# Transformer block with stick-breaking and differential attention and a feed-forward layer

A Trainium2 kernel in Tile, and a series of changes to it. Each change is traced through the code, then its result is given.

The kernel normalises 512 tokens, turns them into `xT_h`/`xT_l` behind 16 meta columns, and runs eight stick-breaking heads, then eight differential heads, then the output projection and a gated feed-forward layer. Most fp32 matmul operands are split into a high and a low `F32R` part, and `mm3` sums three products in PSUM; many weight products use a seven-product block scheme. A stick-breaking head takes softplus of its scores on ScalarE and VectorE, sums it from the right with `tensor_tensor_scan`, and applies `Exp`; `attn_out` then turns the weights on TensorE and VectorE and multiplies them by the values. Head generators yield so that the next head's projection units run between their steps. Tags with one to four slots, and dependencies tracked between writers and readers of each tile, order the engines.

## The inputs

The reference program's inputs, by name, type and shape:

~~~text
x: float32 [1, 512, 1024]
meta: float32 [16, 1024]
norm_mix_g: float32 [1, 1024]
w_in: float32 [1, 1024, 6144]
w_gate: float32 [1, 1024, 2048]
b_gate: float32 [1, 2048]
lam_q1: float32 [1, 64]
lam_k1: float32 [1, 64]
lam_q2: float32 [1, 64]
lam_k2: float32 [1, 64]
subln_g: float32 [1, 128]
w_br_sb: float32 [1, 1024, 1024]
w_br_df: float32 [1, 1024, 1024]
w_out: float32 [1, 1024, 1024]
norm_ffn_g: float32 [1, 1024]
w_ffn_gate: float32 [1, 1024, 2816]
w_ffn_up: float32 [1, 1024, 2816]
w_ffn_down: float32 [1, 2816, 1024]
norm_final_g: float32 [1024]
~~~

## The kernel

This version passes the check below. Parts that the changes do not touch are left out, as marked.

~~~python
import math
from contextlib import ExitStack
import concourse.bass as bass
import concourse.tile as tile
from concourse import mybir
from concourse.masks import make_identity
from concourse._compat import with_exitstack
F32 = mybir.dt.float32
F32R = mybir.dt.float32r
BF16 = mybir.dt.bfloat16
AF = mybir.ActivationFunctionType
ALU = mybir.AluOpType
AX = mybir.AxisListType
P = 128
D = 1024
SEQ = 512
NM = 16
L = NM + SEQ
KT = D // P
HL = L // 2
XP = 576
NH = 8
NQ = SEQ // P
DFF = 2816
NFF = DFF // P
EPS = 1e-6
LAM_INIT = 0.8 - 0.6 * math.exp(-0.3 * 0)
SB_SCALE = 128 ** -0.5
DF_SCALE = 0.125
BIG = 1.0e30
EVAC = 150
WARM = 7, 3, 5, 4, 1
STAGE, READY, START = 5, 3, 4
SEVEN = 2
RATE = (1, 2), (1, 2)
@with_exitstack
def block_kernel(ctx: ExitStack, tc: tile.TileContext, x, meta, norm_mix_g, w_in, w_gate, b_gate,
# ... lines 38 to 40 left out
    PSUM = bass.MemoryType.PSUM
    w_in, w_gate, w_br_sb, w_br_df, w_out = (w[0].rearrange("(kt p) c -> p kt c", p=P) for w in (w_in, w_gate, w_br_sb, w_br_df, w_out))
    w_fg, w_fu, w_fd = (w[0].rearrange("(kt p) c -> p kt c", p=P) for w in (w_ffn_gate, w_ffn_up, w_ffn_down))
    const = ctx.enter_context(tc.tile_pool(name="const", bufs=1))
    wpool = ctx.enter_context(tc.tile_pool(name="wpool", bufs=4))
    xtp = ctx.enter_context(tc.tile_pool(name="xtp", bufs=1))
    small = ctx.enter_context(tc.tile_pool(name="small", bufs=4))
    ps_z = ctx.enter_context(tc.tile_pool(name="ps_z", bufs=2, space=PSUM))
    ps_mm = ctx.enter_context(tc.tile_pool(name="ps_mm", bufs=4, space=PSUM))
    def mm_tile():
        return ps_mm.tile([P, 512], F32, tag="mm", name="mm")
    def tr_tile():
        return ps_mm.tile([P, 512], F32, tag="mm", name="tr")
    def z_tile():
        return ps_z.tile([P, 2, 512], F32, tag="z", name="z")
    def use_table(name):
        tc.keep_in_program_order(nc.scalar.preload_act_table_set(name))
    LN_EXP = "natural_log_exp_and_others"
    use_table(LN_EXP)
    cast = {}
    def split(hi, lo, src, lo_eng=None, hi_copy=None):
        cast["last"] = (hi_copy or nc.scalar.copy)(hi, src)
        (lo_eng or nc.vector).tensor_tensor(lo, src, hi.bitcast(F32), op=ALU.subtract)
    stream = []
    def cols(key, view, c0):
        stream.append((key, view, c0, P, 0, KT))
    def rows(key, view, c0, k0):
        stream.append((key, view, c0, 512, k0, k0 + 2))
# ... lines 69 to 91 left out
    sums_dram = ctx.enter_context(tc.tile_pool(name="sums_dram", bufs=1, space=bass.MemoryType.DRAM))
    o_sum = {(n, k0): sums_dram.tile([P, 2, 512], F32, name=f"o{n}_{k0}") for n in ("s1", "s2", "s3", "s4") for k0 in (0, 2)}
    OUT = (("a11", "b11", 0), ("s1", "t1", 2), ("s2", "t2", 0), ("s4", "b22", 2), ("s3", "t3", 0), ("a12", "b21", 1),
# ... lines 95 to 106 left out
    NK = NFF // 2
    DK = range(0, NK, 2)
    w_sum = {(n, k0): sums_dram.tile([P, 2, 512], F32, name=f"d{n}_{k0}") for n in ("s1", "s2", "s3", "s4") for k0 in DK}
    raw_at = {"a11": (0, 0), "a12": (NK, 0), "a21": (0, 512), "a22": (NK, 512)}
    DOWN = (("a11", "b11", 0), ("a12", "b21", 1), ("s1", "t1", 2), ("s2", "t2", 0), ("s4", "b22", 2), ("s3", "t3", 0),
# ... lines 112 to 119 left out
    def summed_in(dst, src, add):
        kw = dict(accum_op=ALU.add, max_dma_last_dim=2048) if add else {}
        paced = mybir.DependencyInfo(mybir.DependencyClass.Sync, mybir.DependencyReason.DATA)
        tc.add_manual_dep(nc.gpsimd.dma_start(dst, src, **kw).ins, cast["last"].ins.name, paced)
    def sum_jobs(raw, kept, ks):
        return [lambda to=to, of=of, k0=k0, i=i: summed_in(kept(to, k0), (raw if of[0] == "a" else kept)(of, k0), i > 3)
                for i, (to, of) in enumerate((("s1", "a21"), ("s2", "a11"), ("s3", "a21"), ("s4", "a12"),
                                              ("s1", "a22"), ("s3", "a11"), ("s2", "s1"), ("s4", "s2")))
                for k0 in ks]
    def raw_down(w, k0):
        k, c0 = raw_at[w]
        return w_fd[:, k + k0:k + min(k0 + 2, NK), c0:c0 + 512]
    def raw_out(w, k0):
        k, c0 = out_at[w]
        return w_out[:, k + k0:k + k0 + 2, c0:c0 + 512]
    background = sum_jobs(raw_out, lambda w, k0: o_sum[w, k0], (0, 2)) + sum_jobs(raw_down, lambda w, k0: w_sum[w, k0][:, 0:min(2, NK - k0)], DK)
    ticks = [0]
    def tick(num=1, den=2):
        ticks[0] += 1
        if background and ticks[0] * num // den > (ticks[0] - 1) * num // den:
            background.pop(0)()
# ... lines 141 to 147 left out
    def sevens(key):
        return key[0] == "sb" and key[1] >= SEVEN
    def stage_one():
# ... lines 151 to 156 left out
        if key[0] == "fu" and key[1] > 1:
            if "w" not in fpools:
                return False
            st = fpools["w"].tile([P, KT, P], F32, tag="wsu", bufs=2, name="wsu")
        elif sevens(key) and key[2] == 1:
            st = fpools["a"].tile([P, KT, P], F32, tag="wsu", name="wsu")
        else:
# ... lines 164 to 166 left out
            elif slot < 0:
                st = wpool.tile([P, 1024 // cw, cw], F32, tag="wst", bufs=3, name="wst")[:, 0:k1 - k0]
# ... lines 169 to 174 left out
    def stage(upto):
        while len(staged) < upto and stage_one():
            pass
    def parts(n):
        k, _, _, cw, k0, k1 = stream[n]
        loaded[k] = tuple(wpool.tile([P, 1024 // cw, cw], F32R, tag=t, name=t)[:, 0:k1 - k0] for t in ("wh", "wl"))
        return loaded[k]
    def generic(n):
        wh, wl = parts(n)
        split(wh, wl, staged[n], nc.gpsimd if n < 3 else None)
    K1, K2 = slice(0, 4), slice(4, 8)
    def chunk():
        return tuple(wpool.tile([P, KT, P], F32R, tag=t, name=t) for t in ("wh", "wl"))
    def c1(f, g, u, pool, bufs):
        wh, wl = chunk()
        split(wh, wl, g)
        ops[f, "a11"], ops[f, "a12"] = (wh[:, K1], wl[:, K1]), (wh[:, K2], wl[:, K2])
    def c2(f, g, u, pool, bufs):
        s = pool.tile([P, KT, P], F32, tag="s21", bufs=bufs, name="s21")
        first = nc.vector.tensor_tensor(s[:, K2], u[:, K1], u[:, K2], op=ALU.add)
        if f in (2, 3):
            behind = mybir.DependencyInfo(mybir.DependencyClass.Sync, mybir.DependencyReason.DATA)
            tc.add_manual_dep(first.ins, cast["hn" if f == 2 else "bf"].ins.name, behind)
# ... lines 198 to 202 left out
    def c3(f, g, u, pool, bufs):
        nc.vector.tensor_tensor(u[:, K1], g[:, K1], u[:, K1], op=ALU.add)
        wh, wl = chunk()
        split(wh, wl, u)
        ops[f, "s3"], ops[f, "a22"] = (wh[:, K1], wl[:, K1]), (wh[:, K2], wl[:, K2])
    def c4(f, g, u, pool, bufs):
        s = ops[f, "s"]
        nc.vector.tensor_tensor(g[:, K2], s[:, K1], g[:, K2], op=ALU.add)
        wh, wl = chunk()
        split(wh[:, K1], wl[:, K1], g[:, K2])
        ops[f, "s4"] = wh[:, K1], wl[:, K1]
# ... lines 214 to 233 left out
    def weights(key):
# ... lines 235 to 240 left out
        return loaded[key]
    def mm3(ps, pairs, start=True, stop=True, skip=False):
        n = len(pairs)
        for i, (ah, al, bh, bl) in enumerate(pairs):
            nc.tensor.matmul(ps, lhsT=ah, rhs=bh, start=(start and i == 0), stop=False, skip_group_check=skip)
            nc.tensor.matmul(ps, lhsT=ah, rhs=bl, start=False, stop=False, skip_group_check=skip)
            nc.tensor.matmul(ps, lhsT=al, rhs=bh, start=False, stop=(stop and i == n - 1), skip_group_check=skip)
    def proj(ps, w, act, tok, ks=(0, KT)):
        (wh, wl), (ah, al) = w, act
        mm3(ps, [(wh[:, k], wl[:, k], ah[:, k, tok], al[:, k, tok]) for k in range(*ks)], ks[0] == 0, ks[1] == KT)
# ... lines 251 to 261 left out
        def first():
            cell["ps"] = mm_tile()
            proj(cell["ps"], weights(key), act, tok, (0, 4))
        def second():
            proj(cell["ps"], weights(key), act, tok, (4, KT))
            with tc.high_priority(offset=EVAC):
                evac(cell["ps"])
        return [first, second]
    xv = x[0].rearrange("(t p) d -> p t d", p=P)
    xtp.tile([P, 48], F32, name="pad_x")
    xT_h = xtp.tile([P, KT, XP], F32R, tag="xT_h", name="xT_h")
    xT_l = xtp.tile([P, KT, XP], F32R, tag="xT_l", name="xT_l")
    xT = (xT_h, xT_l)
    ydram = ctx.enter_context(tc.tile_pool(name="ydram", bufs=1, space=bass.MemoryType.DRAM))
    y_count, y_out = [0], []
    tA = xtp.tile([P, 2, 2, 4, HL], F32R, tag="y_sb", name="tA")
    y_part = {n: [ydram.tile([P, SEQ], F32, name=f"{n}_{f}") for f in range(KT)] for n in ("y_sb", "y_df")}
    mid = ExitStack()
    opool = mid.enter_context(tc.tile_pool(name="opool", bufs=2))
    def gate_tile(br):
        return opool.tile([P, XP], F32, tag=f"sg{br}", name="sg")[:, 0:SEQ]
    xs = opool.tile([P, NQ, D], F32, tag="y_df", name="xs", bufs=1)
    prow = opool.tile([33, P], F32, tag="sg1", name="prow")
    mt = opool.tile([P, P], F32, tag="sg1", name="mt")
# ... lines 286 to 290 left out
    stage(2)
    for t in range(2, NQ):
        nc.sync.dma_start(xs[:, t], xv[:, t])
    stage(4)
    nc.sync.dma_start(prow[8:16], norm_ffn_g[0].rearrange("(r c) -> r c", c=P))
    nc.sync.dma_start(prow[16:32], b_gate[0].rearrange("(r c) -> r c", c=P))
    nc.sync.dma_start(prow[32:33], subln_g)
    ident = const.tile([P, P], F32, name="ident")
    make_identity(nc, ident)
    dist = const.tile([P, L], F32, name="dist")
    ones_r = const.tile([P, P], F32R, name="ones_r")
    eps_t = const.tile([P, 1], F32, name="eps_t")
    pcol = const.tile([P, 33], F32, name="pcol")
    g_mix, g_ffn, bg = pcol[:, 0:8], pcol[:, 8:16], pcol[:, 16:32]
    def rstd(ss, n=1, scale=1.0 / D, more=None):
        v, r, u = (small.tile([P, n], F32, tag=f"rs_{c}{n}", name="rs", bufs=2 if n == 1 else 1) for c in "vru")
        nc.scalar.activation(r, ss, AF.Ln, scale=scale, bias=eps_t if more is None else more)
        nc.vector.tensor_scalar(v, ss, scale, EPS if more is None else more, op0=ALU.mult, op1=ALU.add)
        nc.scalar.activation(r, r, AF.Exp, scale=-0.5)
# ... lines 310 to 322 left out
    QT = slice(NM, L)
    ALL = slice(0, SEQ)
    att = ExitStack()
    ap_ = att.enter_context(tc.tile_pool(name="att", bufs=1))
    fpools["a"] = ap_
    onesf = ap_.tile([P, P], F32, tag="w3", name="onesf")
    v_s = ap_.tile([P, P], F32, name="v_s")
    nc.gpsimd.memset(v_s, 0.0)
    a_s = ap_.tile([P, 256], F32, name="a_s")
    nc.gpsimd.memset(a_s, 0.0)
    resets = ap_.tile([P, L], F32, tag="bias", name="resets")
    def kv_units(key, evac):
        def unit(hf):
            s = slice(hf * HL, (hf + 1) * HL)
            ps = mm_tile()
            proj(ps[:, 0:HL], weights(key), xT, s)
            with tc.high_priority(offset=EVAC):
                evac(ps[:, 0:HL], s)
        return [lambda: unit(0), lambda: unit(1)]
    def product(f, w, t, ps, start):
        (wh, wl), (th, tl) = ops[f, w], t
        mm3(ps, [(wh[:, k], wl[:, k], th[:, k], tl[:, k]) for k in range(4)], start, True, True)
    H1, H2 = slice(0, HL), slice(HL, L)
    xsum = {}
    def seven_units(f, vT, k_neg):
        e, qq = [], []
        def pair():
            return opool.tile([P, 2, HL], F32, tag="sg1", name="qq")
        def run(w, t, i, start):
            prepare(prep_at[{"a": c1, "s": c2}[w[0]] if w in ("a11", "a12", "s1", "s2") else c4 if w == "s4" else c3, f] + READY)
            product(f, w, xsum[t], e[i], start)
        def u1():
            e.extend(mm_tile()[:, 0:HL] for _ in range(3))
            qq.extend((pair(), pair()))
            run("a11", "b11", 0, True)
            run("a12", "b21", 1, True)
            with tc.high_priority(offset=EVAC):
                nc.scalar.copy(qq[0][:, 0], e[0])
                nc.vector.tensor_tensor(vT[:, H1], e[1], qq[0][:, 0], op=ALU.add)
        def u2():
            run("s2", "t2", 0, False)
            with tc.high_priority(offset=EVAC):
                nc.scalar.copy(qq[0][:, 1], e[0])
            run("s1", "t1", 2, True)
        def u3():
            run("s3", "t3", 0, False)
            with tc.high_priority(offset=EVAC):
                nc.scalar.copy(qq[1][:, 0], e[0])
                nc.vector.scalar_tensor_tensor(qq[1][:, 1], e[2], -1.0, qq[1][:, 0], op0=ALU.mult, op1=ALU.subtract)
                k_neg(qq[1][:, 1], H2, 1.0)
# ... lines 373 to 380 left out
    def kv_all(br, h, k_evac, d):
        vu, turn = v_units((br, h, 2), d)
        if sevens((br, h, 1)):
            return seven_units((br, h), d["vT"], k_evac), turn
        return kv_units((br, h, 1), lambda ps, s: k_evac(ps, s, 1.0)) + vu, turn
    tB = {}
    def sum_units():
# ... lines 388 to 394 left out
        def steps(ks):
            f = {n: opool.tile([P, 2, HL], F32, tag=f"sg{i % 2}", name="f_" + n) for i, n in enumerate(("t1", "t2", "t3", "t4"))}
            def whole(n, b):
                k, s = half[b]
                k = slice(k.start + ks.start, k.start + ks.stop)
                nc.vector.tensor_tensor(f[n], xT_h[:, k, s].bitcast(F32), xT_l[:, k, s].bitcast(F32), op=add)
            def cut(n, scale=1.0):
                th, tl = (v[:, ks] for v in xsum[n])
                nc.scalar.activation(th, f[n], AF.Copy, scale=scale)
                nc.vector.scalar_tensor_tensor(tl, f[n], scale, th.bitcast(F32), op0=ALU.mult, op1=sub)
            def s1():
                whole("t1", "b11")
                whole("t3", "b12")
                nc.vector.tensor_tensor(f["t1"], f["t1"], f["t3"], op=sub)
                whole("t2", "b22")
                nc.vector.tensor_tensor(f["t3"], f["t2"], f["t3"], op=sub)
                nc.vector.tensor_tensor(f["t2"], f["t1"], f["t2"], op=add)
            def s2():
                whole("t4", "b21")
                nc.vector.tensor_tensor(f["t4"], f["t2"], f["t4"], op=sub)
                cut("t2", -1.0)
                for n in ("t1", "t3", "t4"):
                    cut(n)
            return s1, s2
        return [u for ks in (slice(0, 2), slice(2, 4)) for u in steps(ks)]
    def v_units(key, d):
        vT = d["vT"] = ap_.tile([P, L], F32, tag="vT", bufs=1, name="vT")
        def turn():
            vf = ap_.tile([P, 2, P], F32, tag="vf", bufs=2, name="vf")
            vh = ap_.tile([P, 3, P], F32R, tag="vh", bufs=2, name="vh")
            vl = ap_.tile([P, 3, P], F32R, tag="vl", bufs=2, name="vl")
            pt, p5 = tr_tile(), tr_tile()
            for j in range(4):
                nc.tensor.transpose(pt[:, j * P:(j + 1) * P], vT[:, j * P:(j + 1) * P], ident)
            pv = pt.rearrange("p (j c) -> p j c", c=P)
            nc.scalar.copy(vh, pv[:, 0:3])
            nc.vector.tensor_tensor(vl, pv[:, 0:3], vh.bitcast(F32), op=ALU.subtract)
            nc.scalar.copy(vf[:, 0], pt[:, 3 * P:4 * P])
            nc.scalar.copy(v_s.rearrange("p (t q) -> p t q", q=32)[:, :, 32 - NM:32],
                           vT[:, NM:L].rearrange("p (t q) -> p t q", q=P)[:, :, P - NM:P])
            nc.tensor.transpose(p5[:, 0:P], v_s, ident)
            nc.scalar.copy(vf[:, 1], p5[:, 0:P])
            d["v"] = (vf, vh, vl)
        return kv_units(key, lambda ps, s: nc.scalar.copy(vT[:, s], ps)), turn
    def attn_out(blocks, d, lo_rows, banks):
        qn = P - lo_rows
        off = (0, 512, 896)
        a_h = ap_.tile([P, 1152], F32R, tag="a_h", name="a_h")
        a_l = ap_.tile([P, 1152], F32R, tag="a_l", name="a_l")
        a_f = ap_.tile([P, P], F32, tag="a_f", name="a_f")
        def turn(j, pt):
            n = 512 - j * P
            for t in range(j, NQ):
                nc.tensor.transpose(pt[:, (t - j) * P:(t - j + 1) * P], blocks(t, j * P, (j + 1) * P), ident)
            if j == 2:
                nc.tensor.transpose(pt[:, 384:512], blocks(3, 3 * P, 4 * P), ident)
            c = slice(off[j], off[j] + n)
            nc.scalar.copy(a_h[:, c], pt[:, 0:n])
            nc.vector.tensor_tensor(a_l[:, c], pt[:, 0:n], a_h[:, c].bitcast(F32), op=ALU.subtract)
        def turn_first():
            for j, pt in enumerate(banks(2)):
                turn(j, pt)
            for t in range(NQ):
                b = blocks(t, (t + 1) * P - 32 + NM, (t + 1) * P + NM)
                for i in range(qn // 32):
                    nc.vector.transpose(a_s[32 * t:32 * t + 32, t * qn + 32 * i:t * qn + 32 * i + 32],
                                        b[lo_rows + 32 * i:lo_rows + 32 * i + 32])
        def turn_rest():
            p2 = banks(1)[0]
            turn(2, p2)
            nc.scalar.copy(a_f, p2[:, 384:512])
        def weighted():
            vf, vh, vl = d["v"]
            ps = z_tile()[:, 0]
            for j in range(3):
                n = 512 - j * P
                mm3(ps[:, j * P:512], [(vh[:, j], vl[:, j], a_h[:, off[j]:off[j] + n], a_l[:, off[j]:off[j] + n])], j == 0, False)
            nc.tensor.matmul(ps[:, 3 * P:512], lhsT=vf[:, 0], rhs=a_f, start=False, stop=False)
            nc.tensor.matmul(ps.rearrange("p (t q) -> p t q", q=P)[:, :, lo_rows:P], lhsT=vf[:, 1],
                             rhs=a_s[:, 0:4 * qn], start=False, stop=True)
            return ps
        return turn_first, turn_rest, weighted
    def sb_units(h):
        d = {}
        qh = ap_.tile([P, SEQ], F32R, tag="qh", name="qh")
        ql = ap_.tile([P, SEQ], F32R, tag="ql", name="ql")
        kh = ap_.tile([P, L], F32R, tag="kh", name="kh")
        kl = ap_.tile([P, L], F32R, tag="kl", name="kl")
        d["q"], d["k"] = (qh, ql), (kh, kl)
        def q_evac(ps):
            nc.scalar.activation(qh, ps, AF.Copy, scale=SB_SCALE)
            nc.vector.scalar_tensor_tensor(ql, ps, SB_SCALE, qh.bitcast(F32), op0=ALU.mult, op1=ALU.subtract)
        def k_evac(ps, s, scale):
            nc.scalar.activation(kh[:, s], ps, AF.Copy, scale=scale)
            nc.vector.scalar_tensor_tensor(kl[:, s], ps, scale, kh[:, s].bitcast(F32), op0=ALU.mult, op1=ALU.subtract)
        kv, turn = kv_all("sb", h, k_evac, d)
        q = halves(("sb", h, 0), xT, QT, q_evac, h == 0)
        return d, q + kv if h < SEVEN else kv[0:3] + q + kv[3:], turn
    def sb_head(h, d, o_h, o_l):
        qh, ql = d["q"]
        kh, kl = d["k"]
        zA, zB = z_tile(), z_tile()
        def score(o, t, k0, k1):
            q = slice(t * P, (t + 1) * P)
            mm3(o, [(qh[:, q], ql[:, q], kh[:, k0:k1], kl[:, k0:k1])])
        score(zA[:, 0, 0:256], 0, 0, 256)
        score(zA[:, 0, 144:416], 1, 0, 272)
        score(zA[:, 1, 0:416], 2, 0, 416)
        score(zB[:, 0, 0:HL], 3, 0, HL)
        score(zB[:, 1, 0:HL], 3, HL, L)
        res = []
        for z, n in ((zA, 416), (zB, HL)):
            zz = z[:, :, 0:n]
            e = ap_.tile([P, 2, n], F32, tag=("w2" if n == 416 else "w1"), name="e")
            s = ap_.tile([P, 2, n], F32, tag=("w3" if n == 416 else "w0"), name="s")
            nc.scalar.activation(e, zz, AF.Abs)
            nc.scalar.activation(e, e, AF.Exp, scale=-1.0)
            nc.scalar.activation(e, e, AF.Ln, bias=1.0)
            nc.vector.scalar_tensor_tensor(s, zz, 0.0, e, op0=ALU.max, op1=ALU.add)
            sf = s.rearrange("p a b -> p (a b)")
            for a, b in (((0, 144), (144, 416), (416, 816)) if n == 416 else ((0, L),)):
                f = sf[:, a:b][:, ::-1]
                nc.vector.tensor_tensor_scan(f, resets[:, L - (b - a):][:, ::-1], f, BIG, op0=ALU.mult, op1=ALU.add)
            nc.vector.tensor_tensor(s, zz, s, op=ALU.subtract)
            nc.scalar.activation(s, s, AF.Exp)
            res.append(sf)
        base = ((0, 0), (0, 144), (0, 416), (1, 0))
        zs = []
        def banks(n):
            if n == 1:
                return [zs[0][:, 1]]
            zs.extend((z_tile(), z_tile()))
            return [z[:, 0] for z in zs]
        t1, t2, av = attn_out(lambda t, k0, k1: res[base[t][0]][:, base[t][1] + k0:base[t][1] + k1], d, 96, banks)
        yield 4 if h + 1 < SEVEN else 5
        t1()
        yield 1
        t2()
        yield 1
        ps = av()
        nc.scalar.copy(o_h, ps)
        nc.vector.tensor_tensor(o_l, ps, o_h.bitcast(F32), op=ALU.subtract)
    def df_units(h):
        d = {}
        hs = (slice(0, 64), slice(64, 128))
        if h % 2:
            both = opool.tile([P, 4 * L + 2 * SEQ], F32R, tag="y_df", name="dqk", bufs=1)
            q = [both[:, 4 * L + c * SEQ:4 * L + (c + 1) * SEQ] for c in range(2)]
            k = [both[:, 2 * c * L:2 * (c + 1) * L].rearrange("p (a l) -> p a l", a=2) for c in range(2)]
        else:
            q = [ap_.tile([P, SEQ], F32R, tag=("qh", "ql")[c], name=f"dq{c}") for c in range(2)]
            k = [ap_.tile([P, 2, L], F32R, tag=("kh", "kl")[c], name=f"dk{c}") for c in range(2)]
        d["q"], d["k"] = q, k
        def q_evac(ps):
            for c in range(2):
                a, b = hs[c], hs[1 - c]
                nc.scalar.activation(q[c][a], ps[a], AF.Copy, scale=DF_SCALE)
                nc.vector.scalar_tensor_tensor(q[c][b], ps[a], DF_SCALE, q[c][a].bitcast(F32),
                                               op0=ALU.mult, op1=ALU.subtract)
        def k_evac(ps, s, scale):
            for c in range(2):
# ... lines 556 to 559 left out
                if s.stop == L:
                    nc.gpsimd.dma_start(k[c][hs[1 - c]].bitcast(F32), k[c][a].bitcast(F32))
        kv, turn = kv_all("df", h, k_evac, d)
        return d, halves(("df", h, 0), xT, QT, q_evac) + kv, turn
    late = []
    def df_head(h, d, o_h, o_l):
        q, k = d["q"], d["k"]
        bias = ap_.tile([P, L], F32, tag="bias", name="bias")
        nc.gpsimd.tensor_scalar(bias, dist, -(2.0 ** -(h + 1)), None, op0=ALU.mult)
        mx = small.tile([P, NQ, 2], F32, tag="mx", name="mx", bufs=2)
        ls = small.tile([P, NQ, 2], F32, tag="ls", name="ls", bufs=2)
        prs = [ap_.tile([P, 2, 144 + t * P], F32, tag=f"w{t}", name="pr") for t in range(NQ)]
        def score(o, t, c, k0, k1):
            qs = slice(t * P, (t + 1) * P)
            nc.tensor.matmul(o, lhsT=q[c][:, qs], rhs=k[c][:, 0, k0:k1], start=True, stop=False)
            nc.tensor.matmul(o, lhsT=q[c][:, qs], rhs=k[c][:, 1, k0:k1], start=False, stop=True)
        def biased(t, c, zz, po, bb):
            nc.vector.tensor_tensor_reduce(po, zz, bb, scale=1.0, scalar=-3.0e38, op0=ALU.add, op1=ALU.max,
                                           accum_out=mx[:, t, c:c + 1])
        def scores(t):
            n = 144 + t * P
            z = z_tile()
            for c in range(2):
                score(z[:, c, 0:max(n, 256)], t, c, 0, max(n, 256))
            for c in range(2):
                biased(t, c, z[:, c, 0:n], prs[t][:, c], bias[:, L - n:L])
            maps(t)
        def scores3(c):
            two = lambda v: v.rearrange("p (a b) -> p a b", a=2)
            z = z_tile()
            for hf in range(2):
                score(z[:, hf, 0:HL], 3, c, hf * HL, (hf + 1) * HL)
            biased(3, c, z[:, :, 0:HL], two(prs[3][:, c]), two(bias))
        def maps(t):
            pr = prs[t]
            nm = small.tile([P, 2], F32, tag="nm", name="nm")
            nc.vector.tensor_scalar(nm, mx[:, t], -1.0, None, op0=ALU.mult)
            for c in range(2):
                nc.scalar.activation(pr[:, c], pr[:, c], AF.Exp, bias=nm[:, c:c + 1], accum_out=ls[:, t, c:c + 1])
            with tc.high_priority(offset=EVAC):
                rc = small.tile([P, 2], F32, tag="rc", name="rc")
                nc.vector.reciprocal(rc, ls[:, t])
                nc.vector.tensor_tensor(rc, rc, cn, op=ALU.mult)
                nc.vector.tensor_scalar(pr[:, 0], pr[:, 0], rc[:, 0:1], None, op0=ALU.mult)
                nc.vector.scalar_tensor_tensor(pr[:, 0], pr[:, 1], rc[:, 1:2], pr[:, 0], op0=ALU.mult, op1=ALU.add)
# ... lines 605 to 612 left out
        yield 1
        scores3(1)
        maps(3)
        t1, t2, av = attn_out(lambda t, k0, k1: prs[t][:, 0, k0:k1], d, 64, lambda n: [tr_tile() for _ in range(n)])
        yield 3 if h < NH - 1 else 2
        t1()
        yield 1
        t2()
        yield 1
        ps = av()
        of = ap_.tile([P, SEQ], F32, tag="of", name="of")
        sq = ap_.tile([P, SEQ], F32, tag="sq", name="sq")
        sqh = ap_.tile([P, SEQ], F32R, tag="a_h", name="sqh")
        sql = ap_.tile([P, SEQ], F32R, tag="a_l", name="sql")
        nc.scalar.copy(of, ps)
        eng = nc.gpsimd if h < NH - 1 else nc.vector
        eng.tensor_tensor(sq, of, of, op=ALU.mult)
        split(sqh, sql, sq, lo_eng=eng)
        def norm():
            pv = tr_tile()
            nc.tensor.matmul(pv, lhsT=ones_r, rhs=sql, start=True, stop=False)
            nc.tensor.matmul(pv, lhsT=ones_r, rhs=sqh, start=False, stop=True)
            nc.scalar.activation(sq, pv, AF.Ln, bias=eps_c)
            nc.scalar.activation(sq, sq, AF.Exp, scale=-0.5)
            nc.vector.scalar_tensor_tensor(sq, pv, var_max, sq, op0=ALU.is_le, op1=ALU.mult)
# ... lines 638 to 641 left out
    def y_units(name, i, o):
        def unit(fs):
            wh, wl = weights((name, i))
            for f in fs:
                ps = mm_tile()
                cs = slice(f % 4 * P, (f % 4 + 1) * P)
                mm3(ps, [(wh[:, k, cs], wl[:, k, cs], o[0][:, k], o[1][:, k]) for k in range(2)])
                if y_out:
                    ys = y_out[0][:, y_count[0] % KT]
                elif y_count[0] % 2:
                    ys = ap_.tile([P, SEQ], F32, tag="ys", bufs=2, name="ys")
                else:
                    ys = gate_tile(0)
                y_count[0] += 1
                nc.scalar.copy(ys, ps)
                if i < 2:
                    nc.gpsimd.dma_start(y_part[name][f], ys)
                else:
                    nc.gpsimd.dma_start(y_part[name][f], ys, accum_op=ALU.add)
        f0 = i % 2 * 4
        return [lambda: unit((f0, f0 + 1)), lambda: unit((f0 + 2, f0 + 3))]
    def gate(br, f, dst, func):
        def evac(ps):
            nc.scalar.activation(dst, ps, func, bias=bg[:, br * 8 + f:br * 8 + f + 1])
        return halves(("gate", br, f), xT, QT, evac)
    g_part = [ydram.tile([P, SEQ], F32, name=f"g_{br}") for br in range(2)]
    def gate_out(br):
        g = gate_tile(0)
        first, second = gate(br, 0, g, AF.Identity)
        def rest():
            second()
            nc.gpsimd.dma_start(g_part[br], g)
        return [first, rest]
    g_sub = const.tile([P, 1], F32, name="g_sub")
    cn = const.tile([P, 16], F32, name="cn")[:, 0:2]
    csc, nlam = cn[:, 0:1], cn[:, 1:2]
    eps_c = const.tile([P, 1], F32, name="eps_c")
    var_max = const.tile([P, 1], F32, name="var_max")
    def df_constants():
        nc.vector.tensor_scalar(g_sub, pcol[:, 32:33], 1.0 - LAM_INIT, None, op0=ALU.mult)
        lam4 = opool.tile([P, 4, 64], F32, tag="sg1", name="lam4")
        for i, v in enumerate((lam_q1, lam_k1, lam_q2, lam_k2)):
            nc.sync.dma_start(lam4[:, i], v.broadcast_to([P, 64]))
        lp = opool.tile([P, 2, 64], F32, tag="sg1", name="lp")
        lv = lam4.rearrange("p (a b) c -> p a b c", b=2)
        nc.vector.tensor_tensor(lp, lv[:, :, 0], lv[:, :, 1], op=ALU.mult)
        ls2 = small.tile([P, 2], F32, tag="ls2", name="ls2")
# ... lines 689 to 698 left out
    E = mybir.EngineType
    order = ExitStack()
    order.enter_context(tc.manual_schedule(engines={E.PE, E.DVE, E.Activation}))
    warm = ap_.tile([P, 512], BF16, tag="s21", name="warm")
    warm_w = [opool.tile([P, P], BF16, tag="sg0", name="warm_w") for _ in range(2)]
# ... lines 704 to 708 left out
    def warm_up(n, to=ps_w, w=512):
        for i in range(n):
            nc.tensor.matmul(to[:, 0:w], lhsT=warm_w[i % 2], rhs=warm[:, 0:w], start=True, stop=True)
# ... lines 712 to 715 left out
    sqm = ap_.tile([P, P], F32, tag="w1", name="sqm")
    junk = [opool.tile([P, 512], F32, tag=tag, name="junk") for tag in ("o_l", "o_h")]
    sums = {}
    def squares(t, a, on_act):
        if a == 0:
            sums[t] = [small.tile([P, 1], F32, tag=f"ss{i}", name="ss", bufs=2) for i in range(2)]
# ... lines 722 to 729 left out
    def root(t):
        return rstd(sums[t][1], more=sums[t][0])
    def scale_x(t, a, r, on_act=False):
        half = xs[:, t, a * 512:(a + 1) * 512]
        if on_act:
            nc.scalar.activation(half, half, AF.Copy, scale=r)
        else:
            nc.vector.tensor_scalar(half, half, r, None, op0=ALU.mult)
    def turn_x(t):
        for k in range(KT):
            c = k // 4 * 256 + t % 2 * P
            nc.tensor.transpose(tb[k % 4][:, c:c + P], xs[:, t, k * P:(k + 1) * P], ident)
    def evac_x(half, k):
        cs = slice(NM + half * 256, NM + (half + 1) * 256)
        p = tb[k % 4][:, k // 4 * 256:(k // 4 + 1) * 256]
        nc.scalar.activation(xT_h[:, k, cs], p, AF.Copy, scale=g_mix[:, k:k + 1])
        nc.vector.scalar_tensor_tensor(xT_l[:, k, cs], p, g_mix[:, k:k + 1], xT_h[:, k, cs].bitcast(F32),
                                       op0=ALU.mult, op1=ALU.subtract)
    for n in range(START):
        parts(n)
    def split_part(n, a, b, hi=nc.scalar.copy, lo=nc.gpsimd.tensor_tensor):
        wh, wl = loaded[stream[n][0]]
        hi(wh[:, a:b], staged[n][:, a:b])
        lo(wl[:, a:b], staged[n][:, a:b], wh[:, a:b].bitcast(F32), op=ALU.subtract)
# ... lines 754 to 762 left out
    ssm = small.tile([P, NM], F32, tag="ssm", name="ssm", bufs=1)
# ... lines 764 to 772 left out
    gm = ap_.tile([P, NM, KT], F32, tag="w2", name="gm")
# ... lines 774 to 795 left out
    units[0]()
    split(xT_h[:, :, 0:NM], xT_l[:, :, 0:NM], gm.rearrange("p m k -> p k m"))
    tb = [zA[:, 1], mm_tile(), zB[:, 1], mm_tile()]
    squares(3, 0, False)
    squares(3, 1, False)
    squares(2, 0, True)
    squares(2, 1, True)
    r2 = root(2)
    r3 = root(3)
    r2 = r2()
    scale_x(2, 0, r2)
    scale_x(2, 1, r2, True)
    r3 = r3()
    scale_x(3, 0, r3)
    scale_x(3, 1, r3, True)
    split_part(2, 0, 8, hi=nc.vector.tensor_copy)
    units[2]()
# ... lines 813 to 817 left out
    units[1]()
    warm_up(2, zA[:, 0], 64)
    split_part(3, 0, 8, lo=on_dve)
    stage(5)
    units[3]()
    units[4]()
    nc.gpsimd.iota(dist, pattern=[[-1, L]], base=16 + 384, channel_multiplier=1, allow_small_or_imprecise_dtypes=True)
    nc.scalar.activation(dist, dist, AF.Abs)
    nc.gpsimd.memset(dist[0:64, L - 64:L], BIG)
    pm = mm_tile()
    nc.tensor.transpose(pm[:, 0:33], prow, ident[0:33, 0:33])
    nc.vector.tensor_copy(pcol[:, 8:33], pm[:, 8:33])
    nc.gpsimd.memset(resets, 1.0)
    nc.vector.tensor_scalar(resets[:, 399:399 + P], ident, -1.0, 1.0, op0=ALU.mult, op1=ALU.add)
    nc.vector.tensor_copy(ones_r, onesf)
    order.close()
    units[5]()
    turn()
    todo = []
    for br in range(2):
        name, head = (("y_sb", sb_head), ("y_df", df_head))[br]
        if br:
            nc.gpsimd.memset(a_s, 0.0)
            y_out.append(xtp.tile([P, KT, SEQ], F32, tag="y_sb", name="y_out"))
        for h in range(NH):
            if (br, h) == (0, 0):
                tB["t"] = opool.tile([P, 2, 2, 4, HL], F32R, tag="y_df", name="tB", bufs=1)
# ... lines 845 to 847 left out
            if h % 2 == 0:
                o = [opool.tile([P, 2, SEQ], F32R, tag=t, name=t) for t in ("o_h", "o_l")]
            if h + 1 < NH:
                nd, units, turn = (sb_units, df_units)[br](h + 1)
            elif br == 0:
                nd, units, turn = df_units(0)
            else:
                units, turn = [], None
            more = todo.pop(0) if todo else []
            if br == 0 and h < 2:
                more = gate_out(h)
            if turn is None:
                sg0 = [gate_tile(br) for br in range(2)]
                units = more + gate(0, 1, sg0[0], AF.Identity) + gate(1, 1, sg0[1], AF.Identity)
            else:
                units = units + more[0:1] + [turn] + more[1:]
            if (br, h) == (0, 0):
                for i, u in enumerate(sums):
                    units[i] = lambda a=units[i], b=u: (a(), b())
            for n in head(h, d, o[0][:, h % 2], o[1][:, h % 2]):
                for _ in range(min(n, len(units))):
# ... lines 869 to 887 left out
    mgp = mid.enter_context(tc.tile_pool(name="mgp", bufs=1))
    mg_h = mgp.tile([P, KT, SEQ], F32R, name="mg_h")
    mg_l = mgp.tile([P, KT, SEQ], F32R, name="mg_l")
    def y_back(f):
        got = []
        for name in ("y_sb", "y_df"):
            y = mgp.tile([P, SEQ], F32, tag=name, name=name, bufs=2)
# ... lines 895 to 899 left out
    tp = tp_ctx.enter_context(tc.tile_pool(name="tp", bufs=1, side="right"))
    tsum = {n: tuple(tp.tile([P, 4, 256], F32R, name=f"{n}_{c}") for c in "hl") for n in ("t1", "t2", "t4")}
    mf = opool.tile([P, 4 * D], F32, tag="y_df", name="mf", bufs=1)
# ... lines 903 to 905 left out
    def cut(to, k, src, scale=1.0):
        th, tl = (v[:, k] for v in to)
        nc.scalar.activation(th, src, AF.Copy, scale=scale)
        nc.vector.scalar_tensor_tensor(tl, src, scale, th.bitcast(F32), op0=ALU.mult, op1=sub)
# ... lines 910 to 951 left out
    hres = xtp.tile([P, NQ, D], F32, tag="y_sb", name="hres")
    for t in range(NQ):
        nc.gpsimd.dma_start(hres[:, t], xv[:, t])
    ssq = [small.tile([P, 2], F32, tag=f"ssq{t}", bufs=2, name="ssq") for t in range(NQ)]
    hT_h, hT_l = (xtp.tile([P, NM + KT * SEQ], F32R, tag=t, name=n)[:, NM:].rearrange("p (k t) -> p k t", t=SEQ)
# ... lines 957 to 964 left out
    hn = opool.tile([P, NQ, D], F32, tag="y_df", name="hn", bufs=1)
    bf = [[opool.tile([P, 4, 256], F32, tag=t, name="bf") for _ in range(2)] for t in ("o_h", "o_l")]
    def normed(t):
        r = rstd(ssq[t][:, 1:2], more=ssq[t][:, 0:1])()
        cast["hn"] = nc.vector.tensor_scalar(hn[:, t], hres[:, t], r, None, op0=ALU.mult)
# ... lines 970 to 1002 left out
    def done(t):
        normed(t)
        if t == 2:
            turned(0)
# ... lines 1007 to 1016 left out
    def to_out(t, half, ps, op, last=False):
# ... lines 1018 to 1020 left out
        if last:
            sq = mgp.tile([P, 512], F32, tag="y_sb", bufs=2, name="sq")
# ... lines 1023 to 1051 left out
    plain = [(n, f) for f in range(2) for n in ("fg", "fu")]
    def early_products(blocks, tok):
        for i in blocks:
            proj(early[i][:, tok], weights(plain[i]), hT, tok)
    early_products((0, 1), T1)
    bank = {}
    def rows_of(f):
        return f, staged[at_of["fg", f]], staged[at_of["fu", f]] if len(staged) > at_of["fu", f] else None, fpools.get("w"), 2
    def first(f):
        bank[f] = [mm_tile()[:, 0:256], mm_tile()[:, 0:256]]
        product(f, "a11", tsum["b11"], bank[f][0], True)
        product(f, "a12", tsum["b21"], bank[f][1], True)
# ... lines 1064 to 1071 left out
    with tc.tile_pool(name="ffn", bufs=1) as fp:
        aT = fp.tile([P, NFF, SEQ], F32, name="aT")
        gF = fp.tile([P, D], F32, name="gF")
        nc.gpsimd.dma_start(gF, norm_final_g.rearrange("(o d) -> o d", o=1).broadcast_to([P, D]))
        inner = ExitStack()
        fw = inner.enter_context(tc.tile_pool(name="ffw", bufs=1))
# ... lines 1078 to 1083 left out
        def ready(upto):
            for fn, f in jobs[made["n"]:upto]:
                if fn is not generic:
                    stage(at_of["fu", f] + 1)
                else:
                    stage(f + 3)
                fn(*((f,) if fn is generic else rows_of(f)))
                if fn is c4:
                    stage(at_of["fu", f] + 6)
            made["n"] = max(made["n"], upto)
        def at_job(fn, f):
            return jobs.index((fn, f))
        def quarter(name, bufs=2):
            return fw.tile([P, 256], F32, tag=name, bufs=bufs, name=name)
        def first_out(f):
            e1, e2 = bank[f]
            sg = fw.tile([P, SEQ], F32, tag="sg", bufs=2, name="sg")
            bank[f] = e1, e2, z_tile()[:, 0, 0:256], sg
            with tc.high_priority(offset=EVAC):
                q1 = quarter("q1")
                nc.scalar.copy(q1, e1)
                nc.vector.tensor_tensor(sg[:, T1], e2, q1, op=ALU.add)
            nc.scalar.activation(sg[:, T1], sg[:, T1], AF.Silu)
        def second(f):
            e1, e2, e3, sg = bank[f]
            qx, qy = quarter("qx"), quarter("qy")
            product(f, "s2", tsum["t2"], e1, False)
            with tc.high_priority(offset=EVAC):
                nc.scalar.copy(qx, e1)
            ready(at_job(c3, f) + 2)
            product(f, "s1", tsum["t1"], e3, True)
            product(f, "s3", tsum["t3"], e1, False)
            with tc.high_priority(offset=EVAC):
                nc.scalar.copy(qy, e1)
                nc.vector.tensor_tensor(qy, e3, qy, op=ALU.add)
            return qx, qy
        def third(f, qx, qy):
            e1, e2, e3, sg = bank[f]
            product(f, "a22", tsum["t4"], e1, False)
            with tc.high_priority(offset=EVAC):
                nc.vector.scalar_tensor_tensor(aT[:, f, T1], e1, -1.0, sg[:, T1], op0=ALU.mult, op1=ALU.mult)
            product(f, "s4", tsum["b22"], e3, False)
            with tc.high_priority(offset=EVAC):
                nc.vector.tensor_tensor(sg[:, T2], e3, qx, op=ALU.add)
            nc.scalar.activation(sg[:, T2], sg[:, T2], AF.Silu)
            nc.vector.scalar_tensor_tensor(aT[:, f, T2], qy, -1.0, sg[:, T2], op0=ALU.mult, op1=ALU.mult)
        for f in range(2):
            sg = fw.tile([P, SEQ], F32, tag="sg", bufs=2, name="sg")
# ... lines 1132 to 1138 left out
        order_of = [(w, b, e, k0) for w, b, e in DOWN for k0 in DK]
        pair = {"b11": (0, T1), "b21": (NK, T1), "b22": (NK, T2), "t1": (0, T1), "t3": (0, T2), "t4": (NK, T1)}
        part = {}
        def block(b, k0):
            n = min(2, NK - k0)
            if b == "t2":
                return part["t2"][:, k0:k0 + n]
            k, cs = pair[b]
            return aT[:, k + k0:k + k0 + n, cs]
        def act_parts(upto):
            for i in range(len(acts), min(len(order_of), upto)):
# ... lines 1150 to 1152 left out
                a = pool.tile([P, 2, 2, 256], F32R, tag=tag, bufs=bufs, name="da")
# ... lines 1154 to 1157 left out
        def token_sum(name, k0):
            b11, b12, b21, b22 = block("t1", k0), block("t3", k0), block("b21", k0), block("b22", k0)
            to, x, y, op = {"t1": (b11, b11, b12, ALU.subtract), "t2": (block("t2", k0), b11, b22, ALU.add),
                            "t3": (b12, b22, b12, ALU.subtract), "t4": (b21, block("t2", k0), b21, ALU.subtract)}[name]
            nc.vector.tensor_tensor(to, x, y, op=op)
# ... lines 1163 to 1178 left out
        dw = inner.enter_context(tc.tile_pool(name="dw", bufs=1, reuse_waits="tile"))
        def down_weights(key):
            ready(jobs.index((generic, at_of[key])) + READY)
            stage(at_of[key] + READY + 6)
            return loaded[key]
        fpools["down"] = down_weights
        fpools["slots"] = xtp.tile([P, NM + KT * SEQ], F32, tag="xT_l", name="slots")[:, NM:].rearrange(
            "p (a b c) -> p a b c", a=4, b=2)
        part["t2"] = xtp.tile([P, NM + KT * SEQ], F32, tag="xT_h", name="t2f")[:, NM:NM + NK * 256].rearrange(
# ... lines 1188 to 1197 left out
        ssq = [small.tile([P, 2], F32, tag=f"ssq{t}", bufs=2, name="ssq") for t in range(NQ)]
        D1, D2 = slice(0, 512), slice(512, D)
        def to_res(t, cs, ps, op):
            nc.vector.tensor_tensor(hres[:, t, cs], hres[:, t, cs], ps, op=op)
        def summed(t, cs):
            sq = dw.tile([P, 512], F32, tag="y_sb", bufs=2, name="sq")[:, 0:cs.stop - cs.start]
# ... lines 1204 to 1209 left out
        def gained(t, cs):
            if t not in outs:
                outs[t] = dw.tile([P, D], F32, tag="outs", name="outs", bufs=2)
                nc.gpsimd.tensor_tensor(outs[t][:, D1], hres[:, t, D1], gF[:, D1], op=ALU.mult)
            nc.gpsimd.tensor_tensor(outs[t][:, cs], hres[:, t, cs], gF[:, cs], op=ALU.mult)
# ... lines 1215 to 1278 left out
_INS = ['x', 'meta', 'norm_mix_g', 'w_in', 'w_gate', 'b_gate', 'lam_q1', 'lam_k1', 'lam_q2', 'lam_k2', 'subln_g',
        'w_br_sb', 'w_br_df', 'w_out', 'norm_ffn_g', 'w_ffn_gate', 'w_ffn_up', 'w_ffn_down', 'norm_final_g']
_OUTS = [((1, SEQ, D), 'float32')]
def kernel(**inputs):
# ... lines 1283 to 1289 left out
    for name in _INS:
        a = _np.ascontiguousarray(inputs[name])
        arrays[f"in_{name}_dram"] = a
        args.append(nc.dram_tensor(f"in_{name}_dram", a.shape, _mybir.dt.from_np(a.dtype), kind="ExternalInput").ap())
    for i, (shape, dtype) in enumerate(_OUTS):
        dt = _mybir.dt.from_np(_np.dtype(dtype))
        args.append(nc.dram_tensor(f"out_{i}_dram", shape, dt, kind="ExternalOutput").ap())
# ... lines 1297 to 1302 left out
~~~

## The check

Each version is built for the chip and then run in the instruction-level simulator with its race detector on. The run must end, and the outputs must be finite and agree with the reference within bounds. A version can fail by a data race (a PSUM bank conflict among them), a semaphore race, a deadlock, NaN or inf, wrong values, a read of memory that it has not written, or a refusal by the build. The simulator fills memory that was never written with NaN and refuses most reads of bytes that still belong to an earlier tile. Tile gives a tile its slot at its first write; tiles of one tag take their slots in the order in which the code first writes them, while other ready work may be reordered; a deadlock over slots is found when the kernel is built.

## Change 1, to the kernel above

~~~diff
--- before.py
+++ after.py
@@ -297,7 +297,9 @@
     nc.sync.dma_start(prow[32:33], subln_g)
     ident = const.tile([P, P], F32, name="ident")
     make_identity(nc, ident)
+    mask_b = const.tile([P, 144], BF16, name="mask_b")
     dist = const.tile([P, L], F32, name="dist")
+    ident_b = const.tile([P, P], BF16, name="ident_b")
     ones_r = const.tile([P, P], F32R, name="ones_r")
     eps_t = const.tile([P, 1], F32, name="eps_t")
     pcol = const.tile([P, 33], F32, name="pcol")
@@ -330,7 +332,6 @@
     nc.gpsimd.memset(v_s, 0.0)
     a_s = ap_.tile([P, 256], F32, name="a_s")
     nc.gpsimd.memset(a_s, 0.0)
-    resets = ap_.tile([P, L], F32, tag="bias", name="resets")
     def kv_units(key, evac):
         def unit(hf):
             s = slice(hf * HL, (hf + 1) * HL)
@@ -430,7 +431,7 @@
             nc.scalar.copy(vh, pv[:, 0:3])
             nc.vector.tensor_tensor(vl, pv[:, 0:3], vh.bitcast(F32), op=ALU.subtract)
             nc.scalar.copy(vf[:, 0], pt[:, 3 * P:4 * P])
-            nc.scalar.copy(v_s.rearrange("p (t q) -> p t q", q=32)[:, :, 32 - NM:32],
+            nc.scalar.copy(v_s.rearrange("p (t q) -> p t q", q=32)[:, :, 0:NM],
                            vT[:, NM:L].rearrange("p (t q) -> p t q", q=P)[:, :, P - NM:P])
             nc.tensor.transpose(p5[:, 0:P], v_s, ident)
             nc.scalar.copy(vf[:, 1], p5[:, 0:P])
@@ -446,23 +447,23 @@
             n = 512 - j * P
             for t in range(j, NQ):
                 nc.tensor.transpose(pt[:, (t - j) * P:(t - j + 1) * P], blocks(t, j * P, (j + 1) * P), ident)
-            if j == 2:
-                nc.tensor.transpose(pt[:, 384:512], blocks(3, 3 * P, 4 * P), ident)
             c = slice(off[j], off[j] + n)
             nc.scalar.copy(a_h[:, c], pt[:, 0:n])
             nc.vector.tensor_tensor(a_l[:, c], pt[:, 0:n], a_h[:, c].bitcast(F32), op=ALU.subtract)
         def turn_first():
-            for j, pt in enumerate(banks(2)):
+            for j, pt in enumerate(banks()):
                 turn(j, pt)
+        def turn_rest():
+            p2, pt = banks()
+            turn(2, p2)
+            nc.tensor.transpose(pt[:, 384:512], blocks(3, 3 * P, 4 * P), ident)
             for t in range(NQ):
-                b = blocks(t, (t + 1) * P - 32 + NM, (t + 1) * P + NM)
-                for i in range(qn // 32):
-                    nc.vector.transpose(a_s[32 * t:32 * t + 32, t * qn + 32 * i:t * qn + 32 * i + 32],
-                                        b[lo_rows + 32 * i:lo_rows + 32 * i + 32])
-        def turn_rest():
-            p2 = banks(1)[0]
-            turn(2, p2)
-            nc.scalar.copy(a_f, p2[:, 384:512])
+                b = blocks(t, (t + 1) * P - 32 * t, (t + 1) * P + NM)
+                nc.tensor.transpose(pt[0:32 * t + NM, t * qn:(t + 1) * qn], b[lo_rows:P], ident[lo_rows:P, lo_rows:P])
+            nc.scalar.copy(a_f, pt[:, 384:512])
+            for t in range(NQ):
+                r, c = slice(32 * t, 32 * t + NM), slice(t * qn, (t + 1) * qn)
+                (nc.scalar.copy if t < 2 else nc.vector.tensor_copy)(a_s[r, c], pt[r, c])
         def weighted():
             vf, vh, vl = d["v"]
             ps = z_tile()[:, 0]
@@ -512,17 +513,17 @@
             nc.scalar.activation(e, e, AF.Ln, bias=1.0)
             nc.vector.scalar_tensor_tensor(s, zz, 0.0, e, op0=ALU.max, op1=ALU.add)
             sf = s.rearrange("p a b -> p (a b)")
-            for a, b in (((0, 144), (144, 416), (416, 816)) if n == 416 else ((0, L),)):
+            for a, b in (((0, 144), (144, 416), (416, 832)) if n == 416 else ((0, L),)):
                 f = sf[:, a:b][:, ::-1]
-                nc.vector.tensor_tensor_scan(f, resets[:, L - (b - a):][:, ::-1], f, BIG, op0=ALU.mult, op1=ALU.add)
+                nc.vector.tensor_tensor_scan(f, f, f, 0.0, op0=ALU.add, op1=ALU.bypass)
             nc.vector.tensor_tensor(s, zz, s, op=ALU.subtract)
             nc.scalar.activation(s, s, AF.Exp)
             res.append(sf)
         base = ((0, 0), (0, 144), (0, 416), (1, 0))
         zs = []
-        def banks(n):
-            if n == 1:
-                return [zs[0][:, 1]]
+        def banks():
+            if zs:
+                return [z[:, 1] for z in zs]
             zs.extend((z_tile(), z_tile()))
             return [z[:, 0] for z in zs]
         t1, t2, av = attn_out(lambda t, k0, k1: res[base[t][0]][:, base[t][1] + k0:base[t][1] + k1], d, 96, banks)
@@ -613,7 +614,7 @@
         yield 1
         scores3(1)
         maps(3)
-        t1, t2, av = attn_out(lambda t, k0, k1: prs[t][:, 0, k0:k1], d, 64, lambda n: [tr_tile() for _ in range(n)])
+        t1, t2, av = attn_out(lambda t, k0, k1: prs[t][:, 0, k0:k1], d, 64, lambda: (tr_tile(), tr_tile()))
         yield 3 if h < NH - 1 else 2
         t1()
         yield 1
@@ -827,9 +828,11 @@
     pm = mm_tile()
     nc.tensor.transpose(pm[:, 0:33], prow, ident[0:33, 0:33])
     nc.vector.tensor_copy(pcol[:, 8:33], pm[:, 8:33])
-    nc.gpsimd.memset(resets, 1.0)
-    nc.vector.tensor_scalar(resets[:, 399:399 + P], ident, -1.0, 1.0, op0=ALU.mult, op1=ALU.add)
+    nc.gpsimd.memset(mask_b, 0.0)
+    nc.gpsimd.affine_select(out=mask_b, in_=mask_b, pattern=[[-1, 144]], compare_op=ALU.is_gt,
+                            fill=-BIG, base=0, channel_multiplier=1)
     nc.vector.tensor_copy(ones_r, onesf)
+    nc.vector.tensor_copy(ident_b, ident)
     order.close()
     units[5]()
     turn()
~~~

The change drops `resets`, scans `f` as a plain sum from 0.0, builds `mask_b` and `ident_b`, and turns the diagonal blocks with matrix transposes. Two things are to be checked: whether every key that a query must not see still gets weight zero from the new scan and `Exp`, and whether the rows of `a_s` filled in `turn_rest` match those of `v_s`.

`score(o, t, k0, k1)` issues only the three matmuls of `mm3`, so every column it writes in `zA` and `zB` holds a plain q·k, hidden keys included. In the removed scan the state began at `BIG` and was zeroed at column 399 + p of 528, so row p kept only keys up to that column. The new scan begins at 0.0. `mask_b` and `ident_b` are written, but no matmul reads them.

Take t = 0, row 0, in `sf[:, 0:144]`. Keys 0 to 15 are visible and keys 16 to 143 are hidden. The scan meets key 143 first, so its sum is softplus(z) alone, and `Exp` of z minus that sum is sigmoid(z), a real weight. The 128 hidden softplus terms also enlarge the sum of each visible key.

`v_s` holds keys 128(t+1) to 128(t+1)+15 at columns 32t to 32t+15. In `turn_rest`, `b` starts 32t keys earlier, so rows 32t to 32t+15 of `pt` and `a_s` are those keys. The rows match, and `weighted` adds future values into every query block.

Verdict: it gives wrong values.

Result: the version gave wrong values.

~~~text
output 0 (1, 512, 1024): relative error 3.707e-01 (under 2e-2 is asked for); farthest at (0, 244, 597): 2.2524678707122803 for -0.1799624264240265
~~~

## Change 2, to the kernel above

~~~diff
--- before.py
+++ after.py
@@ -297,7 +297,9 @@
     nc.sync.dma_start(prow[32:33], subln_g)
     ident = const.tile([P, P], F32, name="ident")
     make_identity(nc, ident)
+    mask_b = const.tile([P, 144], BF16, name="mask_b")
     dist = const.tile([P, L], F32, name="dist")
+    ident_b = const.tile([P, P], BF16, name="ident_b")
     ones_r = const.tile([P, P], F32R, name="ones_r")
     eps_t = const.tile([P, 1], F32, name="eps_t")
     pcol = const.tile([P, 33], F32, name="pcol")
@@ -330,7 +332,6 @@
     nc.gpsimd.memset(v_s, 0.0)
     a_s = ap_.tile([P, 256], F32, name="a_s")
     nc.gpsimd.memset(a_s, 0.0)
-    resets = ap_.tile([P, L], F32, tag="bias", name="resets")
     def kv_units(key, evac):
         def unit(hf):
             s = slice(hf * HL, (hf + 1) * HL)
@@ -430,7 +431,7 @@
             nc.scalar.copy(vh, pv[:, 0:3])
             nc.vector.tensor_tensor(vl, pv[:, 0:3], vh.bitcast(F32), op=ALU.subtract)
             nc.scalar.copy(vf[:, 0], pt[:, 3 * P:4 * P])
-            nc.scalar.copy(v_s.rearrange("p (t q) -> p t q", q=32)[:, :, 32 - NM:32],
+            nc.scalar.copy(v_s.rearrange("p (t q) -> p t q", q=32)[:, :, 0:NM],
                            vT[:, NM:L].rearrange("p (t q) -> p t q", q=P)[:, :, P - NM:P])
             nc.tensor.transpose(p5[:, 0:P], v_s, ident)
             nc.scalar.copy(vf[:, 1], p5[:, 0:P])
@@ -452,17 +453,19 @@
             nc.scalar.copy(a_h[:, c], pt[:, 0:n])
             nc.vector.tensor_tensor(a_l[:, c], pt[:, 0:n], a_h[:, c].bitcast(F32), op=ALU.subtract)
         def turn_first():
-            for j, pt in enumerate(banks(2)):
+            for j, pt in enumerate(banks()):
                 turn(j, pt)
+        def turn_rest():
+            p2, pt = banks()
+            turn(2, p2)
+            nc.tensor.transpose(pt[:, 384:512], blocks(3, 3 * P, 4 * P), ident)
             for t in range(NQ):
-                b = blocks(t, (t + 1) * P - 32 + NM, (t + 1) * P + NM)
-                for i in range(qn // 32):
-                    nc.vector.transpose(a_s[32 * t:32 * t + 32, t * qn + 32 * i:t * qn + 32 * i + 32],
-                                        b[lo_rows + 32 * i:lo_rows + 32 * i + 32])
-        def turn_rest():
-            p2 = banks(1)[0]
-            turn(2, p2)
-            nc.scalar.copy(a_f, p2[:, 384:512])
+                b = blocks(t, (t + 1) * P - 32 * t, (t + 1) * P + NM)
+                nc.tensor.transpose(pt[0:32 * t + NM, t * qn:(t + 1) * qn], b[lo_rows:P], ident[lo_rows:P, lo_rows:P])
+            nc.scalar.copy(a_f, pt[:, 384:512])
+            for t in range(NQ):
+                r, c = slice(32 * t, 32 * t + NM), slice(t * qn, (t + 1) * qn)
+                (nc.scalar.copy if t < 2 else nc.vector.tensor_copy)(a_s[r, c], pt[r, c])
         def weighted():
             vf, vh, vl = d["v"]
             ps = z_tile()[:, 0]
@@ -494,14 +497,16 @@
         qh, ql = d["q"]
         kh, kl = d["k"]
         zA, zB = z_tile(), z_tile()
-        def score(o, t, k0, k1):
+        def score(o, t, k0, k1, mo, mn):
             q = slice(t * P, (t + 1) * P)
-            mm3(o, [(qh[:, q], ql[:, q], kh[:, k0:k1], kl[:, k0:k1])])
-        score(zA[:, 0, 0:256], 0, 0, 256)
-        score(zA[:, 0, 144:416], 1, 0, 272)
-        score(zA[:, 1, 0:416], 2, 0, 416)
-        score(zB[:, 0, 0:HL], 3, 0, HL)
-        score(zB[:, 1, 0:HL], 3, HL, L)
+            mm3(o, [(qh[:, q], ql[:, q], kh[:, k0:k1], kl[:, k0:k1])], stop=(mn == 0))
+            if mn:
+                nc.tensor.matmul(o[:, mo:mo + mn], lhsT=ident_b, rhs=mask_b[:, 0:mn], start=False, stop=True)
+        score(zA[:, 0, 0:256], 0, 0, 256, NM, P)
+        score(zA[:, 0, 144:416], 1, 0, 272, NM + P, P)
+        score(zA[:, 1, 0:416], 2, 0, 416, NM + 2 * P, 144)
+        score(zB[:, 0, 0:HL], 3, 0, HL, 0, 0)
+        score(zB[:, 1, 0:HL], 3, HL, L, 400 - HL, P)
         res = []
         for z, n in ((zA, 416), (zB, HL)):
             zz = z[:, :, 0:n]
@@ -512,17 +517,17 @@
             nc.scalar.activation(e, e, AF.Ln, bias=1.0)
             nc.vector.scalar_tensor_tensor(s, zz, 0.0, e, op0=ALU.max, op1=ALU.add)
             sf = s.rearrange("p a b -> p (a b)")
-            for a, b in (((0, 144), (144, 416), (416, 816)) if n == 416 else ((0, L),)):
+            for a, b in (((0, 144), (144, 416), (416, 832)) if n == 416 else ((0, L),)):
                 f = sf[:, a:b][:, ::-1]
-                nc.vector.tensor_tensor_scan(f, resets[:, L - (b - a):][:, ::-1], f, BIG, op0=ALU.mult, op1=ALU.add)
+                nc.vector.tensor_tensor_scan(f, f, f, 0.0, op0=ALU.add, op1=ALU.bypass)
             nc.vector.tensor_tensor(s, zz, s, op=ALU.subtract)
             nc.scalar.activation(s, s, AF.Exp)
             res.append(sf)
         base = ((0, 0), (0, 144), (0, 416), (1, 0))
         zs = []
-        def banks(n):
-            if n == 1:
-                return [zs[0][:, 1]]
+        def banks():
+            if zs:
+                return [z[:, 1] for z in zs]
             zs.extend((z_tile(), z_tile()))
             return [z[:, 0] for z in zs]
         t1, t2, av = attn_out(lambda t, k0, k1: res[base[t][0]][:, base[t][1] + k0:base[t][1] + k1], d, 96, banks)
@@ -613,7 +618,7 @@
         yield 1
         scores3(1)
         maps(3)
-        t1, t2, av = attn_out(lambda t, k0, k1: prs[t][:, 0, k0:k1], d, 64, lambda n: [tr_tile() for _ in range(n)])
+        t1, t2, av = attn_out(lambda t, k0, k1: prs[t][:, 0, k0:k1], d, 64, lambda: (tr_tile(), tr_tile()))
         yield 3 if h < NH - 1 else 2
         t1()
         yield 1
@@ -827,9 +832,11 @@
     pm = mm_tile()
     nc.tensor.transpose(pm[:, 0:33], prow, ident[0:33, 0:33])
     nc.vector.tensor_copy(pcol[:, 8:33], pm[:, 8:33])
-    nc.gpsimd.memset(resets, 1.0)
-    nc.vector.tensor_scalar(resets[:, 399:399 + P], ident, -1.0, 1.0, op0=ALU.mult, op1=ALU.add)
+    nc.gpsimd.memset(mask_b, 0.0)
+    nc.gpsimd.affine_select(out=mask_b, in_=mask_b, pattern=[[-1, 144]], compare_op=ALU.is_gt,
+                            fill=-BIG, base=0, channel_multiplier=1)
     nc.vector.tensor_copy(ones_r, onesf)
+    nc.vector.tensor_copy(ident_b, ident)
     order.close()
     units[5]()
     turn()
~~~

The change adds `mask_b` to the scores by a matmul with `ident_b`, makes the scan a plain sum without `resets`, and turns the diagonal blocks through PSUM. Two things are to be checked: whether each mask matmul covers exactly the hidden keys of its score block inside an open accumulation group, and whether the transposes in `turn_rest` write every element of `pt` copied into `a_f` and `a_s`.

`affine_select` keeps 0.0 where p − j > 0 and fills `-BIG` elsewhere, so row p hides j ≥ p. The offsets `mo` are 16, 144, 272 and 136, the last in a slice that begins at key 264; column j is therefore key 16 + 128t + j each time. For t = 2 the width 144 also hides keys 400 to 415. `mm3` runs with `stop=(mn == 0)`, and the mask matmul follows with `start=False` on columns `mm3` has written. The Trainium skill's PSUM page says such a matmul adds where the written bit is set. Dependencies in PSUM go by bank, so the t = 1 group starts after the t = 0 mask and clears bits, not data. A hidden score near −1e30 has softplus 0 and `Exp` 0.

`blocks(3, 3 * P, 4 * P)` fills all 128 rows of `pt[:, 384:512]`, the source of `a_f`. Transpose t fills rows 0 to 32t+15 of its `qn` columns, inside columns 0 to 255. The copies take rows 32t to 32t+15, matching `v_s`; every other `a_s` element stays zero from `memset`.

Verdict: it passes the check.

Result: the version passed the check.

## Change 3, on top of change 2

~~~diff
--- before.py
+++ after.py
@@ -447,8 +447,6 @@
             n = 512 - j * P
             for t in range(j, NQ):
                 nc.tensor.transpose(pt[:, (t - j) * P:(t - j + 1) * P], blocks(t, j * P, (j + 1) * P), ident)
-            if j == 2:
-                nc.tensor.transpose(pt[:, 384:512], blocks(3, 3 * P, 4 * P), ident)
             c = slice(off[j], off[j] + n)
             nc.scalar.copy(a_h[:, c], pt[:, 0:n])
             nc.vector.tensor_tensor(a_l[:, c], pt[:, 0:n], a_h[:, c].bitcast(F32), op=ALU.subtract)
~~~

The change removes from `turn` the transpose that wrote `blocks(3, 3 * P, 4 * P)` into columns 384:512 when `j == 2`. Two things are to be checked: whether every later read of that block takes it from the `pt` written in `turn_rest`, and whether the copies from `p2` into `a_h` and `a_l` read only columns that the remaining transposes write.

In `turn_rest` the call `turn(2, p2)` is followed by `nc.tensor.transpose(pt[:, 384:512], blocks(3, 3 * P, 4 * P), ident)`, which fills 128 rows and 128 columns of `pt`. The one reader of that block is `nc.scalar.copy(a_f, pt[:, 384:512])`, and for query block t = 3 `weighted` takes keys 384 to 511 only from `a_f`, against `vf[:, 0]`. `p2` and `pt` belong to separate tiles: in `sb_head` the second `banks()` call returns `z[:, 1]` of two tiles, and in `df_head` it returns two `tr_tile()` tiles. The value that reaches `a_f` therefore never came from `p2`.

For j = 2, `n` is 512 − 256 = 256. The loop over t = 2 and 3 writes columns 0 to 127 and 128 to 255 of `p2`. Both copies, into `a_h` and `a_l` at columns 896 to 1151, read `pt[:, 0:n]`, which is exactly those 256 columns. Columns 384 to 511 of `p2` have no reader, so no unwritten element is read. The calls with j = 0 and 1 never took the removed branch. In `df_head`, `p2` is still first written before `pt`, so the order of slots under tag `mm` is unchanged.

Verdict: it passes the check.

Result: the version passed the check.
